# A change to a kernel

A Trainium2 kernel in raw Bass. Each change is traced through the code before it is run; then its result is given, and at the end why.

## The inputs

From the reference program:

~~~python
D_MODEL = 2048
BATCH = 1
SEQ = 256
DEPTH = 1
D_MIX = D_MODEL
HG_DK = 128
HG_DV = 128
HG_WIDTH = D_MIX // 2
HG_HEADS = HG_WIDTH // HG_DV
HG_QK = HG_HEADS * HG_DK
GDN_DK = 128
GDN_DV = 128
GDN_WIDTH = D_MIX - HG_WIDTH
GDN_HEADS = GDN_WIDTH // GDN_DV
GDN_QK = GDN_HEADS * GDN_DK
CONV_K = 4
CHUNK = 64
D_FF = 4 * D_MODEL
N_MOD = 6
EPS = 1e-6
HG_COLS = 2 * HG_QK + 2 * HG_WIDTH
GDN_CONV_CH = 2 * GDN_QK + GDN_WIDTH
GDN_COLS = GDN_CONV_CH + GDN_WIDTH + 2 * GDN_HEADS
IN_COLS = HG_COLS + GDN_COLS
HEAD_DIM = 64
Q_BLOCK = 128
RMS_EPS = 1e-6
MASK_VALUE = -1e30
ALIBI_MAX_EXP = 8.0
FOX_HEADS = 7
NSA_HEADS = 8
NSA_KV_GROUPS = 2
NSA_CMP_LEN = 32
NSA_CMP_STRIDE = 16
NSA_SEL_BLOCK = 64
NSA_TOP_N = 16
NSA_WINDOW = 512
NSA_FORCE_SCORE = 1e4
DIL_CONFIGS = ((128, 1), (512, 4), (2048, 16))
DIL_HEADS_PER_GROUP = 3
DIL_HEADS = DIL_HEADS_PER_GROUP * len(DIL_CONFIGS)
DIFF_HEADS = 4
DIFF_QK_DIM = 64
DIFF_V_DIM = 2 * DIFF_QK_DIM
NSA_KV = NSA_KV_GROUPS * HEAD_DIM
def setup_inputs(seed=0):
    out = dict(first_inputs(seed))
    for name, value in second_inputs(seed + 1).items():
        if name != "x":
            out[name + "_2"] = value
    return out
def setup_inputs(seed=0):
    import zlib
    import numpy as np
    out = dict(_drawn_inputs(seed))
    spreads = {}
    factors = {'post_mix_norm': 3.46,
     'pre_ffn_norm': 3.545,
     'post_ffn_norm': 3.823,
     'hg_norm': 4.441,
     'gdn_norm': 5.573,
     'ada_b_2': 2.953,
     'norm_mix_g_2': 8.0,
     'norm_ffn_g_2': 8.0,
     'fox_f_bias_2': 40.287,
     'nsa_cmp_pos_2': 7.829,
     'diff_lambda_2': 6.421,
     'diff_subln_g_2': 49.244,
     'final_norm_g_2': 21.22}
    for name, (base, spread) in spreads.items():
        noise = np.random.default_rng([zlib.crc32(name.encode()), seed]).standard_normal(out[name].shape)
        drawn = base * np.exp(spread * noise) if base else spread * noise
        out[name] = __import__('jax').numpy.asarray(drawn.astype(out[name].dtype))
    for name, factor in factors.items():
        out[name] = (out[name] * factor).astype(out[name].dtype)
    return out
~~~

## The kernel

This version passes the check below. Parts that the changes do not touch are left out, as marked.

~~~python
from contextlib import ExitStack
import numpy as np
import concourse.bass as bass
from concourse import mybir
ALU = mybir.AluOpType
ACT = mybir.ActivationFunctionType
AX = mybir.AxisListType
F32 = mybir.dt.float32
F32R = mybir.dt.float32r
I32 = mybir.dt.int32
P = 128
SEQ = 256
TT = SEQ // P
D = 2048
KT = D // P
NMOD = 6 * KT
EPS = 1e-6
RING = 2
HALVES = 2
TURN = 8
KG = 4
# ... lines 22 to 27 stand in the diff
VEC_AT = {}
for _name, _rows in VEC_PARTS:
    VEC_AT[_name] = sum(r for n, r in VEC_PARTS[:len(VEC_AT)])
N_VEC = sum(r for _, r in VEC_PARTS)
C_BADA = VEC_AT["b_ada"]
C_PREMIX, C_POSTMIX, C_PREFFN, C_POSTFFN = (VEC_AT["norms"] + 16 * n for n in range(4))
C_HGNORM, C_GDNNORM, C_LB = (VEC_AT["norms"] + n for n in (64, 65, 66))
# ... lines 35 to 38 left out
class Chain:
    def __init__(self, sem):
        self.sem, self.n = sem, 0
    def mark(self, ins):
        self.n += 1
        ins.then_inc(self.sem, 1)
        return self.n
    def link(self, eng, ins):
        eng.wait_ge(self.sem, self.mark(ins))
class Core:
    pass
def bcast(ap, n, axis=1):
    a = ap.unsqueeze(axis)
    return a.to_broadcast(list(a.shape[:axis]) + [n] + list(a.shape[axis + 1:]))
# ... lines 53 to 75 left out
        at = slice(half * rows, (half + 1) * rows)
# ... lines 77 to 92 left out
def level_mask(nc, core, pool, mask, low, n):
    L = LEVELS[n]
# ... lines 95 to 113 left out
def add_bias(nc, core, which, chunk, chunks, bank=ADA_BANK):
    at, n = NT * chunk, NT * chunks
# ... lines 116 to 124 left out
        ins = nc.tensor.matmul(core.ps[FOLD * g:FOLD * (g + 1), bank, column:column + NT * chunks], core.fold[:],
                               parts[:, :, g], start=True, stop=True, skip_group_check=True)
    return ins
class Ada:
    def __init__(self, ctx, nc, core, parts, turns, slots=ASLOTS, ring=None, acc=None, folded=True, rows=None):
        self.slots, self.landed, self.folded = slots, core.ada_landed[slots], folded
        self.nc, self.core, self.turns = nc, core, turns
# ... lines 132 to 153 left out
        at, first = next((at, first) for of, first, _, at in self.groups if of == which)
# ... lines 155 to 159 left out
    def load_when_free(self, queue, i, q):
        steps = KT * self.per_turn
        queue.wait_ge(self.core.ada_steps, i * steps + (KT * self.chunks0 + AK * (q - self.slots + 1)))
# ... lines 163 to 173 left out
    def step(self, dve, i, s):
        nc, core, n = self.nc, self.core, self.per_turn
        c, k = s // KT, s % KT
        which = self.parts[c][1]
        if s == 0:
            if self.folded:
                dve.wait_ge(core.ada_sums_ready, i * n + self.chunks0)
            else:
                dve.wait_ge(core.ada_sums_taken, i * n + (self.chunks0 + 1))
        q = c * AGROUPS + k // AK
        if k % AK == 0:
            dve.wait_ge(self.landed[q % self.slots],
                        i * (16 * self.per_slot) + 16 * (self.landed0 + q // self.slots + 1))
        w = self.ring[:, q % self.slots, k % AK, :]
        acc = self.acc[:, c, k % 2, :]
        number = core.c_act[:, KT * which + k:KT * which + k + 1]
        if k < 2:
            ins = nc.vector.tensor_scalar(acc, w, number, None, ALU.mult)
        else:
            dve.wait_ge(core.ada_steps, i * (KT * n) + (KT * (self.chunks0 + c) + k - 1))
            ins = nc.vector.scalar_tensor_tensor(out=acc, in0=w, scalar=number, in1=acc, op0=ALU.mult,
                                                 op1=ALU.add)
        ins.then_inc(core.ada_steps, 1)
        if k == KT - 1:
            dve.wait_ge(core.ada_steps, i * (KT * n) + KT * (self.chunks0 + c + 1))
            added = nc.vector.tensor_tensor(self.acc[:, c, 0, :], self.acc[:, c, 0, :], self.acc[:, c, 1, :], ALU.add)
            if not self.folded:
                added.then_inc(core.ada_sums_ready, 1)
                return
            added.then_inc(core.ada_folds, 1)
            dve.wait_ge(core.ada_folds, i * (2 * n) + (2 * (self.folds0 + c) + 1))
            nc.vector.transpose(self.acc[:, c, 1, :], self.acc[:, c, 0, :]).then_inc(core.ada_folds, 1)
            dve.wait_ge(core.ada_folds, i * (2 * n) + (2 * (self.folds0 + c) + 2))
            row = self.rows[:, bass.ds(self.row(i, c), 1), :].rearrange("p a b -> p (a b)")
            nc.vector.tensor_reduce(row, self.acc[:, c, 1, :].rearrange("p (b j) -> p b j", j=FOLD), AX.X, ALU.add
                                    ).then_inc(core.ada_sums_ready, 1)
    def sum_part(self, pe, i, c, bank=ADA_BANK):
        nc, core = self.nc, self.core
# ... lines 212 to 222 left out
        nc, core, chunks = self.nc, self.core, self.turns * self.per_turn
        pe.wait_ge(core.ada_sums_ready, self.chunks0 + chunks)
        for which, first, n, at in self.groups:
# ... lines 226 to 254 left out
    at, sums = NT * chunk, NT * PE_CHUNKS.index(chunk)
# ... lines 256 to 268 left out
        ins = nc.scalar.activation(core.hT[:, k, :], core.hT[:, k, :], ACT.Identity, bias=core.mod[:, 0, k:k + 1])
    return ins
SUMS_SETUP = 0
def phase_setup(nc, core, t, ada):
# ... lines 273 to 276 left out
    sq_ready, sums_ready, root_ready = core.norm_sems
    with ExitStack() as ctx:
        x_in, vec_in, c_in, small_in, ones_done, ident_done, vec_t, c_t, x_t, x_free, made = (
            ctx.enter_context(nc.semaphore(n)) for n in
# ... lines 281 to 406 left out
        def _(dve):
            v = core.dve
            def steps(first, end):
# ... lines 410 to 463 left out
        ins = nc.tensor.matmul(core.ps[:, bank, 0:SEQ], core.ones[:], squares(k), start=(k == 0), stop=(k == KT - 1),
                               skip_group_check=True)
# ... lines 466 to 468 left out
        self.nc, self.core, self.link, self.squares, self.ready = nc, core, link, squares, ready
        self.points, self.sum_point = points, sum_point
        self.last = max(points)
# ... lines 472 to 488 left out
        self.nc, self.core, self.link = nc, core, link
        self.squares = lambda k: squares(k, 1)[:, 0, :]
# ... lines 491 to 521 left out
    def __init__(self, nc, core, link, at, square_points, sum_points, gained=None, points=None, sum_point=None):
        self.nc, self.core, self.link, self.at, self.gained = nc, core, link, at, gained
# ... lines 524 to 530 left out
    def squares(self, k):
        return self.core.big[:, self.at + k, :]
# ... lines 533 to 567 left out
    def __init__(self, nc, core, link, gain, which, shift, scale, x_squares, y_squares=None, y=None, y_gain=None,
                 y_gate=None, last_y=None):
        self.nc, self.core, self.link, self.last_y = nc, core, link, last_y
        self.gain, self.which, self.shift, self.scale = gain, which, shift, scale
# ... lines 572 to 579 left out
        link = self.link
# ... lines 581 to 603 left out
        nc, core, v = self.nc, self.core, self.core.dve
# ... lines 605 to 616 left out
        nc, core, link, hT = self.nc, self.core, self.link, self.core.hT
# ... lines 618 to 654 left out
        self.nc, self.core, self.c = nc, core, c
# ... lines 656 to 669 left out
        self.dst, self.squares = dst, squares
    def on_act(self, act, i):
        first = i * (2 * NT) + NT * self.c
        for nt in range(NT):
            self.take_rest(act, i, nt, self.dst[:, first + nt, :])
        for nt in range(NT):
# ... lines 676 to 678 left out
        for nt in range(NT):
# ... lines 680 to 685 left out
        nc, core = self.nc, self.core
        for nt in range(NT):
            self.take_rest(act, i, nt, self.sums[:, nt, :])
        for nt in range(NT):
            self.wait_added(act, i, nt)
            nc.scalar.activation(self.sums[:, nt, :], self.sums[:, nt, :], ACT.Relu).then_inc(core.relu_steps, 1)
        for nt in range(NT):
# ... lines 693 to 697 left out
        for nt in range(NT):
# ... lines 699 to 713 left out
        for nt in range(NT):
            self.tile_done(dve, i, self.c, nt)
            v.mark(self.add_to_x(i, nt, self.main(self.c, nt)))
        for nt in range(NT):
# ... lines 718 to 724 left out
        for nt in range(NT):
            act.wait_ge(self.gate_used, i * NT + (nt + 1))
            self.take_rest(act, i, nt, self.gate[:, nt, :])
        for nt in range(NT):
# ... lines 729 to 731 left out
        for nt in range(NT):
# ... lines 733 to 738 left out
        for nt in range(NT):
# ... lines 740 to 742 left out
        for nt in range(NT):
            self.add_main(dve, i, nt, self.sums[:, nt, :])
        for nt in range(NT):
# ... lines 746 to 750 left out
def phase_split_product(nc, core, name, following, last_step, evictions=None, ada=None, ada_turns=None, entry=None,
# ... lines 752 to 767 left out
    with ExitStack() as ctx:
# ... lines 769 to 771 left out
        ada = Ada(ctx, nc, core, ada, with_ada, ring=ring) if ada else None
# ... lines 773 to 802 left out
        def empty(eng, which, i, c):
# ... lines 804 to 809 left out
            on, step = last_step
# ... lines 811 to 822 left out
        def _(act):
# ... lines 824 to 827 left out
            def high(i, q):
# ... lines 829 to 896 left out
        def _(dve):
# ... lines 898 to 934 left out
            done, last = 0, st.turns - 1
            if entry:
# ... lines 937 to 947 left out
                done = 1
            elif late:
# ... lines 950 to 957 left out
                done = 1
# ... lines 959 to 976 left out
        def _(pe):
# ... lines 978 to 985 left out
            def group(i, q):
                c = q // per_chunk
                two = with_rests(i, c)
# ... lines 989 to 991 left out
                for n, (ks, nts) in enumerate(batches):
                    for k in ks:
# ... lines 994 to 996 left out
                        for nt in nts:
# ... lines 998 to 1001 left out
                            high = w[:, held, 0, nt * P:(nt + 1) * P]
# ... lines 1003 to 1021 left out
            def turn(i):
                for q in range(st.unit):
# ... lines 1024 to 1030 left out
                    for k in range(KG):
                        c, kt = place(q, k)
                        accs = [acc(c, nt) for nt in range(NT)]
                        first, last = kt == 0, kt == tiles_per_turn // 2 - 1
                        cols = [slice(nt * P, (nt + 1) * P) for nt in range(NT)]
# ... lines 1036 to 1055 left out
            done = 0
            if entry:
                entry.sums(pe)
                turn(0)
                done = 1
# ... lines 1061 to 1085 left out
        self.at, self.order = {}, []
        seen = {"act": 0, "dve": 0}
        for name, engine in uses:
# ... lines 1089 to 1092 left out
        self.emptied = {e: ctx.enter_context(nc.semaphore(f"bank_emptied_{e}")) for e in seen}
    def bank(self, name):
        return self.at[name] % self.COUNT
    def wait_empty(self, pe, name):
        before = self.at[name] - self.COUNT
# ... lines 1098 to 1100 left out
    def wait_filled(self, eng, name):
        eng.wait_ge(self.filled, self.at[name] + 1)
class Ring:
    def __init__(self, ctx, nc, name, banks):
        self.banks, self.order, self.at = banks, [], {}
        self.claimed, self.released = {"act": 0, "dve": 0}, {"act": 0, "dve": 0}
        self.filled = ctx.enter_context(nc.semaphore(f"{name}_filled"))
        self.emptied = {e: ctx.enter_context(nc.semaphore(f"{name}_emptied_{e}")) for e in self.claimed}
    def claim(self, pe, name, engine):
        before = len(self.order) - len(self.banks)
# ... lines 1111 to 1114 left out
        self.at[name] = len(self.order)
# ... lines 1116 to 1119 left out
    def bank(self, name):
        return self.banks[self.at[name] % len(self.banks)]
    def wait_filled(self, eng, name):
        eng.wait_ge(self.filled, self.at[name] + 1)
        return self.bank(name)
# ... lines 1125 to 1128 left out
class Pace:
    def __init__(self, programs):
        self.slot, self.programs = -1, programs
    def until(self, slot):
        while self.slot < slot:
            yield
    def at(self, slot):
# ... lines 1136 to 1142 stand in the diff
LEVEL_SLOT, LEVEL_SLOTS, TURN_STEP_SLOT = 78, 15, 4
ADA_SUM_SLOT, TURN_SUM_SLOT, GATE_SLOT = 28, 18, 28
def phase_in_1(nc, core, w_ada, w_in):
    st = core.streams["in_1"]
    big, ps, hT = core.big, core.ps, core.hT
# ... lines 1148 to 1150 left out
    turn_of = {group * HH: turn for turn, group in enumerate(COLUMN_ORDER)}
    flat = lambda a, n: big[:, a:a + n, :].rearrange("p a b -> p (a b)")
# ... lines 1153 to 1160 left out
    steps = ("sig_ready", "f_ready", "lf_ready", "k_ready", "scanned", "diff_ready", "exp_ready", "prod_ready",
# ... lines 1162 to 1167 left out
    with ExitStack() as ctx:
        s = {n: ctx.enter_context(nc.semaphore(n)) for n in steps}
# ... lines 1170 to 1179 left out
        ada = Ada(ctx, nc, core, [(w_ada, 0, 2 * NT, 1)], LAST, IN_1_ASLOTS, ring,
                  rows=core.mod[:].rearrange("p w n -> p (w n)")[:, 2 * NMOD - LAST * NT * P // FOLD:2 * NMOD].rearrange(
                      "p (c b) -> p c b", c=LAST))
# ... lines 1183 to 1201 left out
        def _(pe):
# ... lines 1203 to 1272 left out
            def mean_squares():
                for n in range(4):
                    yield from pace.until(mean_slot + 2 * n)
                    pe.wait_ge(s["sq_ready"], n + 1)
# ... lines 1277 to 1318 left out
        def _(pool):
# ... lines 1320 to 1324 left out
            for part, first in ((0, 0), (1, 0), (2, HH)):
# ... lines 1326 to 1341 left out
                pool.sem_inc(s["convolved"], 1)
        @block.scalar
        def _(act):
            def high_x(n):
# ... lines 1346 to 1350 left out
                nc.scalar.activation(x[:, tiles, 0, :], hT[:, tiles, :], ACT.Copy).then_inc(core.x_high, 4)
# ... lines 1352 to 1369 left out
            def forget():
                yield from pace.until(38)
                evicted(act, HF)
                nc.scalar.activation(flat(HF, HH), flat(HF, HH), ACT.Sigmoid).then_inc(s["sig_ready"], 1)
# ... lines 1374 to 1415 left out
            def outputs():
                for n in range(4):
                    yield from pace.until(head_slot + 2 * n + 5)
                    bank = for_heads.wait_filled(act, ("o", n))
                    nc.scalar.activation(X[:, 0, 512 * n:512 * n + 512], ps[:, bank, :], ACT.Square
                                         ).then_inc(s["sq_ready"], 1)
                    nc.scalar.activation(hT[:, 2 * n:2 * n + 2, :], ps[:, bank, :], ACT.Copy
                                         ).then_inc(for_heads.releases("act", ("o", n)), 1)
            def roots():
                for n in range(4):
                    yield from pace.until(mean_slot + 2 * n + 5)
                    bank = for_heads.wait_filled(act, ("ss", n))
                    nc.scalar.activation(X[:, 1, 512 * n:512 * n + 512], ps[:, bank, :], ACT.Ln, bias=core.eps[:],
                                         scale=1.0 / P).then_inc(for_heads.releases("act", ("ss", n)), 1)
                yield from pace.until(mean_slot + 13)
                act.wait_ge(for_heads.emptied["act"], for_heads.release_of(("ss", 3)))
                nc.scalar.activation(X[:, 1, :], X[:, 1, :], ACT.Exp, scale=-0.5).then_inc(s["rs_ready"], 1)
                for part in range(2):
                    yield from pace.until(mean_slot + 15 + 2 * part)
                    act.wait_ge(for_heads.emptied["act"], for_heads.release_of(("ssq", 4 * part + 3)))
                    nc.scalar.activation(rooted(part), rooted(part), ACT.Exp, scale=-0.5).then_inc(s["qk_rooted"], 1)
                yield from pace.until(mean_slot + 20)
                evicted(act, HG)
                nc.scalar.activation(flat(HG, HH), flat(HG, HH), ACT.Silu).then_inc(s["silu_ready"], 1)
# ... lines 1440 to 1462 left out
        def _(dve):
            v = core.dve
            def last_factors():
# ... lines 1466 to 1470 left out
                dve.wait_ge(v.sem, v.n)
# ... lines 1472 to 1483 left out
            def forget():
# ... lines 1485 to 1495 left out
                nc.vector.tensor_scalar(k_all, X[:, 0, :], -1.0, 1.0, ALU.mult, ALU.add).then_inc(s["k_ready"], 1)
# ... lines 1497 to 1513 left out
            def level(l):
                L = P if l == 0 else LEVELS[l - 1]
# ... lines 1516 to 1548 left out
            def gated():
                o, silu = hT[:, 0:HH, :].rearrange("p a b -> p (a b)"), flat(HG, HH)
                for m in range(2):
                    yield from pace.until(mean_slot + 17 + m)
                    half = slice(m * 1024, (m + 1) * 1024)
                    if m == 0:
                        dve.wait_ge(s["rs_ready"], 1)
# ... lines 1556 to 1572 left out
                for m in range(2):
                    yield from pace.until(mean_slot + 25 + m)
                    half = slice(m * 1024, (m + 1) * 1024)
                    if m == 0:
                        dve.wait_ge(s["silu_ready"], 1)
                        dve.wait_ge(v.sem, scaled)
# ... lines 1579 to 1625 left out
def phase_gdn(nc, core, w_ada):
    big, ps = core.big, core.ps
    flat = lambda a, n: big[:, a:a + n, :].rearrange("p a b -> p (a b)")
    blocks = lambda a: flat(a, HH).rearrange("p (n t) -> p n t", t=P)
    q_all, k_all = flat(GQ, HH), flat(GK, HH)
    inv_levels = list(reversed(LEVELS))[1:]
    NI = len(inv_levels)
    uses = [(("rows", h), "act") for h in range(2)] + [("columns", "dve")]
    uses += [(("rows", h), "act") for h in range(2, 4)] + [(("kk", n), "dve") for n in range(2)]
    uses += [(("rows", h), "act") for h in range(4, HH)] + [(("kk", n), "dve") for n in range(2, 4)]
    for half in range(2):
        uses += [(("nt", n), "dve") for n in range(2 * half, 2 * half + 2)]
        uses += [(("v", n), "act") for n in range(2 * half, 2 * half + 2)]
# ... lines 1639 to 1651 stand in the diff
        n_dve = {name: banks.order[banks.at[name]][1] for name, e in uses if e == "dve"}
# ... lines 1653 to 1678 stand in the diff
        def _(pool):
            nc.gpsimd.affine_select(out=incl[:], in_=core.ones[:], compare_op=ALU.is_ge, fill=0.0,
                                    base=0, pattern=[[1, P]], channel_multiplier=-1)
            core.pool.link(pool, nc.gpsimd.affine_select(out=strict[:], in_=core.ones[:], compare_op=ALU.is_gt,
# ... lines 1683 to 1691 stand in the diff
            for load in range(8, len(GDN_CHUNKS) * AGROUPS):
                ada.load_when_free(pool, 0, load)
        @block.scalar
        def _(act):
            a = core.act
            nc.scalar.activation(rows[:, 0, :], gates[:, 0, :], ACT.Exp).then_inc(eg_ready, 1)
            nc.scalar.activation(rows[:, 1, 0:P], gates[:, 0, 0:P], ACT.Exp, scale=-1.0, bias=gates[:, 0, P - 1:P]
# ... lines 1699 to 1713 left out
            for n in range(4):
                banks.wait_filled(act, ("v", n))
                nc.scalar.activation(big[:, GV + 2 * n:GV + 2 * n + 2, :], ps[:, banks.bank(("v", n)), :], ACT.Copy
                                     ).then_inc(banks.emptied["act"], 1)
            act.wait_ge(banks.emptied["dve"], n_dve["columns"])
            for n in range(2):
                banks.wait_filled(act, ("kt", n))
                for j in range(4):
                    ins = nc.scalar.activation(KTOK[:, 4 * n + j, :], quad_ps(("kt", n))[:, j, :], ACT.Copy,
                                               scale=pc[:, 5, 4 * n + j:4 * n + j + 1])
                ins.then_inc(banks.emptied["act"], 1)
# ... lines 1725 to 1732 stand in the diff
                    nc.scalar.activation(flat(GG, HH), flat(GG, HH), ACT.Silu).then_inc(silu_ready, 1)
                    nc.scalar.preload_act_table_set("natural_log")
            for name, dst in (("vn0", VN[:, 0:HH, :]), ("s", S), ("vn1", VN[:, HH:2 * HH, :])):
                for n in range(2):
                    banks.wait_filled(act, (name, n))
                    nc.scalar.activation(dst[:, 4 * n:4 * n + 4, :], quad_ps((name, n)), ACT.Copy
                                         ).then_inc(banks.emptied["act"], 1)
            for n in range(4):
# ... lines 1741 to 1748 stand in the diff
                                            ACT.Ln, bias=core.eps[:], scale=1.0 / P))
            act.wait_ge(a.sem, a.n)
            for n in range(4):
                nc.scalar.activation(GB[:, 512 * n:512 * n + 512], GB[:, 512 * n:512 * n + 512], ACT.Exp, scale=-0.5
                                     ).then_inc(rs_ready, 1)
        @block.tensor
        def _(pe):
            def fill(name, parts):
                banks.wait_empty(pe, name)
                for out, lhsT, rhs, start, stop in parts:
                    ins = nc.tensor.matmul(out, lhsT, rhs, start=start, stop=stop)
                ins.then_inc(banks.filled, 1)
            def fill_turned(name, sources):
                banks.wait_empty(pe, name)
                for j, s in enumerate(sources):
                    ins = nc.tensor.transpose(quad_ps(name)[:, j, :], s, core.ident[:])
                ins.then_inc(banks.filled, 1)
# ... lines 1766 to 1776 left out
            for j, (of, r, c) in enumerate(((gates, 0, 0), (gates, 0, 1), (gates, 1, 0), (gates, 1, 1), (rows, 0, 1),
                                            (rows, 1, 0))):
                ins = nc.tensor.transpose(ps[:, banks.bank("columns"), j * HH:(j + 1) * HH],
                                          of[:, r, c * P:(c + 1) * P], core.ident[0:HH, 0:HH])
            ins.then_inc(banks.filled, 1)
            fill_rows(2, 4)
            fill_products("kk", k_all, 0, 2)
# ... lines 1784 to 1815 stand in the diff
                fill(("s", n), [(quad_ps(("s", n))[:, j, :], KTOK[:, 4 * n + j, :], VN[:, 4 * n + j, :],
                                 True, True) for j in range(4)])
            for n in range(2):
                pe.wait_ge(banks.emptied["act"], n_act[("s", n)])
                fill(("ks", n), [(quad_ps(("ks", n))[:, j, :], big[:, GK + 4 * n + j, P:SEQ], S[:, 4 * n + j, :],
                                  True, True) for j in range(4)])
# ... lines 1822 to 1828 stand in the diff
            for n in range(4):
                pe.wait_ge(banks.emptied["act"], n_act[("vn1", n // 2)])
                parts = []
                for j in range(2):
                    h = 2 * n + j
                    out = ps[:, banks.bank(("o", n)), j * SEQ:(j + 1) * SEQ]
                    parts += [(out[:, 0:P], VN[:, h, :], QKb[:, 2 * h, :], True, True),
# ... lines 1836 to 1838 left out
            for n in range(4):
                pe.wait_ge(sq_ready, n + 1)
# ... lines 1841 to 1845 left out
        def _(dve):
            v = core.dve
            half_of = lambda a, half: a[:, half * 1024:(half + 1) * 1024]
            NTb, BBb = as_blocks(NT_), as_blocks(BB)
            def distances(first, end):
                for h in range(first, end):
                    dve.wait_ge(banks.emptied["act"], n_act[("rows", h)])
# ... lines 1853 to 1866 left out
            def strict_products(half, masked):
                dve.wait_ge(g1_exp, half + 1)
                for n in range(2 * half, 2 * half + 2):
                    decayed("kk", NT_, n)
                dve.wait_ge(v.sem, masked)
# ... lines 1872 to 1882 stand in the diff
            dve.wait_ge(banks.emptied["dve"], 1)
            nc.vector.scalar_tensor_tensor(out=pc[:, 6, :], in0=pc[:, 3, :], scalar=-1.0, in1=pc[:, 4, :],
                                           op0=ALU.mult, op1=ALU.mult)
            distances(0, 4).then_inc(g1_ready, 1)
# ... lines 1887 to 1923 stand in the diff
                if l == 1:
                    dve.wait_ge(banks.emptied["dve"], n_dve[("qk", 3)])
                    nc.vector.tensor_tensor(as_blocks(QK), as_blocks(QK), bcast(incl[:], 2 * HH), ALU.mult
                                            ).then_inc(qkm_ready, 1)
                if l == 2:
                    dve.wait_ge(eg_bc, 1)
# ... lines 1930 to 1963 stand in the diff
            ada.add_biases(dve)
def phase_swiglu(nc, core, entry, w_ada_2):
    with ExitStack() as ctx:
        gate, sums = (ctx.enter_context(nc.sbuf_tensor(n, [P, NT, SEQ], F32)) for n in ("gate", "up_sums"))
        gate_ready, gate_used = (ctx.enter_context(nc.semaphore(n)) for n in ("gate_ready", "gate_used"))
        nc.vector.sem_inc(gate_used, NT)
# ... lines 1970 to 1988 left out
def phase_write_out(nc, core, link, x_squares, out):
    y = core.big[:, 0:16, :].rearrange("p a b -> p (a b)").rearrange("p (t f) -> p t f", t=TT)
    NB = 2 * KT // NT
    banks = [4, 5, 0, 1, 2, 3, 6, SUMS_COLUMNS]
    blocks = [(t, f) for f in range(KT // NT) for t in range(TT)]
    with ExitStack() as ctx:
        gained, turned, copied_act, copied_dve, stored = (ctx.enter_context(nc.semaphore(n)) for n in (
# ... lines 1996 to 2019 left out
        def _(act):
# ... lines 2021 to 2025 left out
            for n in range(0, NB, 2):
                act.wait_ge(turned, n + 1)
                dst, src, scale = block_of(n)
                nc.scalar.activation(dst, src, ACT.Copy, scale=scale).then_inc(copied_act, 1)
        @block.vector
        def _(dve):
# ... lines 2032 to 2038 left out
            for n in range(1, NB, 2):
                dve.wait_ge(turned, n + 1)
                dst, src, scale = block_of(n)
                nc.vector.tensor_scalar(dst, src, scale, None, ALU.mult).then_inc(copied_dve, 1)
# ... lines 2043 to 2054 left out
FOX, NSA, DIL, DIFF, GROUPS = 7, 8, 9, 4, 2
N_CMP = SEQ // 16 - 1
FAR = 1.0e32
# ... lines 2058 to 2063 left out
def _features(tile, widths, scale=1.0, at=0):
# ... lines 2065 to 2091 left out
    banks = []
# ... lines 2093 to 2102 left out
        at, width, _ = IN_2[2 * i + q // 4]
# ... lines 2104 to 2143 left out
def phase_mixer(nc, core, entry, mix, t, w_ada_2):
    st = core.streams["in_2"]
    g0, x0 = core.split_groups, core.split_phases
    big, ps, tok = core.big, core.ps, tokens(core)
# ... lines 2148 to 2154 left out
    steps = ("iota_done", "dist_f", "causal_done", "evicted", "blocks_ready", "sc_diff", "sc_exp", "p_ready_cmp", "f_z",
# ... lines 2156 to 2160 left out
    with ExitStack() as ctx:
        s = {n: ctx.enter_context(nc.semaphore(n)) for n in steps}
# ... lines 2163 to 2168 left out
        S = sb("scores", [P, 2, 4, PAIRED])
# ... lines 2170 to 2196 left out
        def _(pe):
# ... lines 2198 to 2271 left out
            def pack(n):
                start = PACK_SLOTS[n]
                kind, maps, _, _ = packs[n]
                for m in range(0, len(maps), 2):
# ... lines 2276 to 2278 left out
                    two = maps[m:m + 2]
# ... lines 2280 to 2292 left out
                blocks = 3 * len(maps)
# ... lines 2294 to 2738 left out
        self.nc, self.core = nc, core
        self.squared, self.summed, self.rooted, self.scaled = squared, summed, root, scaled
        flat = lambda at: core.big[:, at:at + DIFF, :].rearrange("p a b -> p (a b)")
        self.squares, self.roots = flat(squares_at), flat(roots_at)
# ... lines 2743 to 2758 left out
        self.nc.scalar.activation(self.roots, self.roots, ACT.Exp, scale=-0.5).then_inc(self.rooted, 1)
# ... lines 2760 to 2778 left out
        core = Core()
        sb = lambda name, shape, dt=F32: ctx.enter_context(nc.sbuf_tensor(name, shape, dt))
        sem = lambda name: ctx.enter_context(nc.semaphore(name))
        core.ps = ctx.enter_context(nc.psum_tensor("accumulators", [P, 8, 512], F32))
        core.xT = sb("x_t", [P, KT, SEQ])
        core.hT = sb("h_t", [P, KT, SEQ])
        core.big = sb("wide", [P, 64, SEQ])
        core.ring = sb("weights", [P, RING, KG, CW])
        core.rows_ring = core.ring[:].rearrange("p s k n -> p s (k n)").rearrange("p s (k n) -> p s k n", n=2 * CW)
        core.cols = sb("small_vectors", [P, N_VEC])
        core.mod = sb("modulation", [P, 2, NMOD])
        core.c_act = sb("c_act", [P, 2 * KT])
        core.aff = sb("affine", [P, 1, KT])
        core.rs = sb("inv_rms", [P, SEQ])
        core.ident, core.ones = (sb(n, [P, P]) for n in ("ident", "ones"))
        core.pick = sb("pick", [HH, HH, P])
        core.eps, core.one = sb("eps", [P, 1]), sb("one", [P, 1])
        core.fold = sb("fold", [P, FOLD])
        core.used = sem("weights_used")
# ... lines 2798 to 2836 left out
            def step(eng, i, tile, acc):
                k = i * (2 * NT) + tile
                squares.square(k, acc)
                return nc.scalar.activation(dst[:, k, :], acc, ACT.Copy)
            return step
        def add_to_x(gate):
            def step(eng, i, tile, acc):
                k = i * (2 * NT) + tile
                x = core.xT[:, bass.ds(k, 1), :].rearrange("p a b -> p (a b)")
                return nc.vector.scalar_tensor_tensor(out=x, in0=acc, scalar=core.mod[:, 1, bass.ds(k + gate, 1)],
                                                      in1=x, op0=ALU.mult, op1=ALU.add)
# ... lines 2848 to 2921 left out
~~~

## The check

Each version is built for the chip and then run in the instruction-level simulator with its race detector on. The run must end, and the outputs must be finite and agree with the reference within bounds. A version can fail by a data race, a semaphore race, a deadlock, NaN or inf, wrong values, a read of memory that it has not written, or a refusal by the build. The simulator fills memory that was never written with NaN and refuses most reads of bytes that still belong to an earlier tile. The race detector takes semaphore waits and drains, with what follows from them, as order. Queue order serves between TensorE's matmuls and transposes, except in the row-tile case below; on another engine it does not order a compute instruction's write after an earlier compute instruction's read, whatever the distance. It also counts as data races, when nothing orders them, two engines on one PSUM bank and 32-partition quadrant, reads included; two matmuls from different row tiles of one tiling mode into one bank and quadrant; and two Pool instructions in which different Q7 cores both read or both write the same 16 partitions, the cores being counted from each operand's start partition. A wait on an engine's compute instruction covers its earlier compute instructions. Most reads of SBUF or PSUM bytes last written under another tensor's name are refused, padding included.

## Change 1, to the kernel above

~~~diff
--- before.py
+++ after.py
@@ -22,6 +22,7 @@
 CW = 512
 NT = CW // P
 HH = 8
+HP = P // 2
 LEVELS = [64, 32, 16, 8, 4, 2, 1]
 HQ, HF, HI, HG, GQ, GK, GV, GG = range(0, 64, 8)
 VEC_PARTS = [("b_ada", 96), ("norms", 82), ("conv", 96), ("b_ada_2", 96), ("norms_2", 49), ("pos", 64)]
@@ -1136,7 +1137,9 @@
         self.slot = slot
         for program in self.programs:
             next(program, None)
-GDN_CHUNKS, FRONT_STEPS = (15, 16, 17), 6
+GDN_CHUNKS = (15, 16, 17)
+LEVEL_STEPS = (2, 2, 2, 2, 2)
+STEPS_BEFORE_KEYS, STEPS_BEFORE_OUTPUTS = 5, 2
 AFTER_REFILL = {2: (2, 3), 3: (4,), 4: (5,), 5: (6, 7), 6: (8,), 7: (9,)}
 X_HIGH_SLOTS = {0: (0,), 3: (1,), 6: (2,), 22: (3,)}
 X_LOW_SLOTS = {0: (0,), 3: (1,), 8: (2,), 23: (3,)}
@@ -1639,13 +1642,11 @@
     uses += [(("kt", n), "act") for n in range(2)]
     for l in range(NI):
         uses += [(("p", l, n), "act") for n in range(4)]
-        for n in range(4):
-            uses += [(("d", l, n), "dve")] if l < NI - 1 else []
-            uses += [(("dt", l, n), "dve")]
+        uses += [(("d", l, n), "dve") for n in range(4)]
         uses += [(("qk", n), "dve") for n in range(4)] if l == 0 else []
     uses += [(("vn0", n), "act") for n in range(2)] + [(("s", n), "act") for n in range(2)]
     uses += [(("ks", n), "dve") for n in range(2)] + [(("vn1", n), "act") for n in range(2)]
-    uses += [(("o", n), "act") for n in range(4)] + [(("ss", n), "act") for n in range(4)]
+    uses += [(("o", n), "dve") for n in range(4)] + [(("ss", n), "act") for n in range(4)]
     with ExitStack() as ctx:
         banks = Banks(ctx, nc, uses)
         n_act = {name: banks.order[banks.at[name]][1] for name, e in uses if e == "act"}
@@ -1653,26 +1654,33 @@
         sem = lambda n: ctx.enter_context(nc.semaphore(n))
         silu_ready, eg_ready, \
             g1_ready, g1_exp, nt_ready, tu_ready, r0_ready, eg_bc, qd_ready, sq_ready, \
-            rs_ready, r1_ready, qkm_ready = (sem(n) for n in (
+            rs_ready, r1_ready, qkm_ready, cleared = (sem(n) for n in (
                 "silu_gg_ready", "eg_ready", "g1_ready", "g1_exp", "nt_ready", "tu_ready", "r0_ready",
-                "eg_bc", "qd_ready", "sq_ready", "rs_ready", "r1_ready", "qkm_ready"))
+                "eg_bc", "qd_ready", "sq_ready", "rs_ready", "r1_ready", "qkm_ready", "inverse_cleared"))
         W = ctx.enter_context(nc.sbuf_tensor("gdn_work", [P, 5, HH * SEQ], F32))
         G1, QK, NT_, GB, BB = (W[:, n, :] for n in range(5))
         rows = ctx.enter_context(nc.sbuf_tensor("gdn_rows", [HH, 2, SEQ], F32))
         gates = core.gates[:].rearrange("p (a t) -> p a t", a=2)
         pc = ctx.enter_context(nc.sbuf_tensor("gdn_token_cols", [P, 8, HH], F32))
         C0, C1, C2, C3 = 0, 8, 16, 24
-        T, U, P1 = blocks(C0), blocks(C1), blocks(C2)
+        squares = lambda a: flat(a, HH // 2).rearrange("p (n t) -> p n t", t=HP)
+        T, UD, P1 = squares(C0), squares(C0 + HH // 2), squares(C2)
+        U, VN = blocks(C1), blocks(C2)
         KTOK, QD = blocks(C3)[:, 0:HH, :], blocks(C3)[:, HH:2 * HH, :]
-        R, VN = blocks(C0), blocks(C2)
+        value = lambda c, h: big[:, GV + h, c * P:(c + 1) * P]
         S = G1.rearrange("p (n t) -> p n t", t=P)[:, 0:HH, :]
         incl, strict = (ctx.enter_context(nc.sbuf_tensor(n, [P, P], F32)) for n in ("incl", "strict"))
         low_mask = ctx.enter_context(nc.sbuf_tensor("low_mask", [P, len(LEVELS), P], F32))
+        low_square, up_square = (ctx.enter_context(nc.sbuf_tensor(n, [P, len(LEVELS), HP], F32)) for n in (
+            "low_square", "up_square"))
+        ident_square = ctx.enter_context(nc.sbuf_tensor("ident_square", [P, HP], F32))
         ada = Ada(ctx, nc, core, [(w_ada, 0, chunk, 1) for chunk in GDN_CHUNKS], 1)
-        steps, points = KT * len(GDN_CHUNKS) - FRONT_STEPS, 4 * NI
         block = ctx.enter_context(nc.Block())
         quad = lambda a, n: a[:, 4 * n:4 * n + 4, :]
         quad_ps = lambda name: ps[:, banks.bank(name), :].rearrange("p (n t) -> p n t", t=P)
+        half_ps = lambda name, n: quad(ps[:, banks.bank(name), :].rearrange("p (n t) -> p n t", t=HP), n)
+        EDGES = (slice(0, HP), slice(HP, P))
+        TOP, LOW = EDGES
         as_blocks = lambda a: a.rearrange("p (n t) -> p n t", t=P)
         made = {}
         @block.gpsimd
@@ -1683,9 +1691,16 @@
                                                          fill=0.0, base=0, pattern=[[1, P]], channel_multiplier=-1))
             made["strict"] = core.pool.n
             ada.first_loads(pool)
-            for n in reversed(range(len(LEVELS))):
+            for edge in EDGES:
+                core.pool.link(pool, nc.gpsimd.tensor_copy(up_square[edge, 1:, :], core.up_mask[edge, 1:, edge]))
+            for n in reversed(range(1, len(LEVELS))):
                 level_mask(nc, core, pool, low_mask, 1, n)
+                for edge in EDGES:
+                    core.pool.link(pool, nc.gpsimd.tensor_copy(low_square[edge, n, :], low_mask[edge, n, edge]))
                 made[n] = core.pool.n
+                if n == len(LEVELS) - 1:
+                    nc.gpsimd.memset(U[LOW, :, TOP], 0.0).then_inc(cleared, 1)
+                    pool.wait_ge(cleared, 1)
                 if n in (4, 2):
                     for load in range(4 + (4 - n), 6 + (4 - n)):
                         ada.load_when_free(pool, 0, load)
@@ -1725,8 +1740,15 @@
             for l in range(NI):
                 for n in range(4):
                     banks.wait_filled(act, ("p", l, n))
-                    nc.scalar.activation(quad(P1, n), quad_ps(("p", l, n)), ACT.Copy
+                    rows_of = LOW if l == NI - 1 else slice(0, P)
+                    nc.scalar.activation(quad(P1, n)[rows_of], half_ps(("p", l, n), 0)[rows_of], ACT.Copy
                                          ).then_inc(banks.emptied["act"], 1)
+                    if l in (2, 3):
+                        if l + n == 2:
+                            act.wait_ge(banks.emptied["act"], n_act[("v", 3)])
+                        for h in (2 * n, 2 * n + 1):
+                            nc.scalar.activation(value(l - 2, h), value(l - 2, h), ACT.Copy,
+                                                 scale=pc[:, l, h:h + 1]).then_inc(r0_ready, 1)
                 if l == 0:
                     nc.scalar.activation(GB, GB, ACT.Exp).then_inc(eg_bc, 1)
                 if l == 1:
@@ -1741,8 +1763,6 @@
                 banks.wait_filled(act, ("o", n))
                 pso = ps[:, banks.bank(("o", n)), :]
                 nc.scalar.activation(BB[:, 512 * n:512 * n + 512], pso, ACT.Square).then_inc(sq_ready, 1)
-                nc.scalar.activation(core.hT[:, HH + 2 * n:HH + 2 * n + 2, :], pso, ACT.Copy
-                                     ).then_inc(banks.emptied["act"], 1)
             for n in range(4):
                 banks.wait_filled(act, ("ss", n))
                 a.mark(nc.scalar.activation(GB[:, 512 * n:512 * n + 512], ps[:, banks.bank(("ss", n)), :],
@@ -1784,32 +1804,47 @@
             fill_rows(4, HH)
             fill_products("kk", k_all, 2, 4)
             NTb = as_blocks(NT_)
+            def in_quad(n):
+                return [(j, 4 * n + j) for j in range(4)]
             for half in range(2):
                 for n in range(2 * half, 2 * half + 2):
                     pe.wait_ge(nt_ready, n + 1)
-                    fill_turned(("nt", n), [NTb[:, 4 * n + j, :] for j in range(4)])
+                    fill(("nt", n), [(half_ps(("nt", n), 0)[e, j, :], NTb[e, m, e], core.ident[e, e], True, True)
+                                     for j, m in in_quad(n) for e in EDGES])
                 for n in range(2 * half, 2 * half + 2):
                     fill_turned(("v", n), [big[:, GV + 2 * n + j // 2, (j % 2) * P:(j % 2 + 1) * P] for j in range(4)])
             for n in range(2):
                 fill_turned(("kt", n), [big[:, GK + 4 * n + j, 0:P] for j in range(4)])
             for l in range(NI):
                 for n in range(4):
-                    pe.wait_ge(tu_ready, 4 * l + n + 1)
-                    fill(("p", l, n), [(quad_ps(("p", l, n))[:, j, :], NTb[:, 4 * n + j, :], T[:, 4 * n + j, :],
-                                        True, True) for j in range(4)])
+                    if l == 0:
+                        pe.wait_ge(tu_ready, n + 1)
+                    else:
+                        pe.wait_ge(banks.emptied["dve"], n_dve[("d", l - 1, n)])
+                    p = half_ps(("p", l, n), 0)
+                    if l < NI - 1:
+                        fill(("p", l, n), [(p[e, j, :], NTb[e, m, e], T[e, m, :], True, True)
+                                           for j, m in in_quad(n) for e in EDGES])
+                    else:
+                        fill(("p", l, n), [(p[LOW, j, :], NTb[TOP, m, LOW], T[TOP, m, :], True, True)
+                                           for j, m in in_quad(n)])
                 for n in range(4):
                     pe.wait_ge(banks.emptied["act"], n_act[("p", l, n)])
+                    d, dt = half_ps(("d", l, n), 0), half_ps(("d", l, n), 1)
                     if l < NI - 1:
-                        fill(("d", l, n), [(quad_ps(("d", l, n))[:, j, :], U[:, 4 * n + j, :], P1[:, 4 * n + j, :],
-                                            True, True) for j in range(4)])
-                    fill(("dt", l, n), [(quad_ps(("dt", l, n))[:, j, :], P1[:, 4 * n + j, :], U[:, 4 * n + j, :],
-                                         True, True) for j in range(4)])
+                        fill(("d", l, n), [(d[e, j, :], UD[e, m, :], P1[e, m, :], True, True)
+                                           for j, m in in_quad(n) for e in EDGES]
+                             + [(dt[e, j, :], P1[e, m, :], UD[e, m, :], True, True)
+                                for j, m in in_quad(n) for e in EDGES])
+                    else:
+                        fill(("d", l, n), [(dt[TOP, j, :], P1[LOW, m, :], UD[LOW, m, :], True, True)
+                                           for j, m in in_quad(n)])
                 if l == 0:
                     fill_products("qk", q_all, 0, 4)
-            pe.wait_ge(tu_ready, 4 * NI + 4)
-            pe.wait_ge(r0_ready, 1)
+            pe.wait_ge(r0_ready, 2 * HH)
             for n in range(2):
-                fill(("vn0", n), [(quad_ps(("vn0", n))[:, j, :], U[:, 2 * (4 * n + j), :], R[:, 4 * n + j, :],
+                pe.wait_ge(banks.emptied["dve"], n_dve[("d", NI - 1, 2 * n + 1)])
+                fill(("vn0", n), [(quad_ps(("vn0", n))[:, j, :], U[:, 2 * (4 * n + j), :], value(0, 4 * n + j),
                                    True, True) for j in range(4)])
             for n in range(2):
                 pe.wait_ge(banks.emptied["act"], n_act[("vn0", n)])
@@ -1822,7 +1857,7 @@
             for n in range(2):
                 pe.wait_ge(r1_ready, n + 1)
                 fill(("vn1", n), [(quad_ps(("vn1", n))[:, j, :], U[:, 2 * (4 * n + j) + 1, :],
-                                   R[:, HH + 4 * n + j, :], True, True) for j in range(4)])
+                                   value(1, 4 * n + j), True, True) for j in range(4)])
             pe.wait_ge(qd_ready, 1)
             pe.wait_ge(qkm_ready, 1)
             QKb = as_blocks(QK)
@@ -1872,11 +1907,15 @@
                 for n in range(2 * half, 2 * half + 2):
                     dve.wait_ge(banks.emptied["dve"], n_dve[("kk", n)])
                     nc.vector.tensor_tensor(quad(NTb, n), quad(NTb, n), quad(BBb, n), ALU.mult).then_inc(nt_ready, 1)
-            nc.vector.tensor_copy(T, bcast(core.ident[:], 2 * HH))
-            v.mark(nc.vector.tensor_copy(U, bcast(core.ident[:], 2 * HH)))
+            def columns_of(a, L, high):
+                return a.rearrange("p n (b two l) -> p n b two l", two=2, l=L)[:, :, :, high, :]
+            def mask_of(squares_of, m, L, high, edge=slice(0, P)):
+                at = squares_of[edge, m, :].rearrange("p (b two l) -> p b two l", two=2, l=L)[:, :, high, :]
+                return bcast(at.bitcast(I32), 4)
+            v.link(dve, nc.vector.tensor_tensor(ident_square[:], core.ident[:, TOP], core.ident[:, LOW], ALU.add))
+            nc.vector.tensor_copy(T, bcast(ident_square[:], 2 * HH))
+            v.mark(nc.vector.tensor_copy(UD, bcast(ident_square[:], 2 * HH)))
             identities = v.n
-            for step in range(4):
-                ada.step(dve, 0, step)
             banks.wait_filled(dve, "columns")
             nc.vector.tensor_copy(pc[:, 0:6, :], ps[:, banks.bank("columns"), 0:6 * HH].rearrange(
                 "p (a h) -> p a h", a=6)).then_inc(banks.emptied["dve"], 1)
@@ -1887,37 +1926,39 @@
             dve.wait_ge(core.pool.sem, made["strict"])
             masked = mask_betas(0)
             distances(4, 5)
-            ada.step(dve, 0, 4)
-            ada.step(dve, 0, 5)
             strict_products(0, masked)
             distances(5, HH).then_inc(g1_ready, 1)
             masked = mask_betas(1)
             strict_products(1, masked)
             dve.wait_ge(v.sem, identities)
             dve.wait_ge(core.pool.sem, made[len(LEVELS) - 1])
+            last = len(LEVELS) - 1
             for n in range(4):
                 banks.wait_filled(dve, ("nt", n))
-                nc.vector.copy_predicated(quad(T, n), bcast(low_mask[:, len(LEVELS) - 1, :].bitcast(I32), 4),
-                                          quad_ps(("nt", n))).then_inc(banks.emptied["dve"], 1)
-                nc.vector.copy_predicated(quad(U, n), bcast(core.up_mask[:, len(LEVELS) - 1, :].bitcast(I32), 4),
-                                          quad(NTb, n)).then_inc(tu_ready, 1)
-            for l, L in enumerate(inv_levels):
+                nc.vector.copy_predicated(columns_of(quad(T, n), 1, 0), mask_of(low_square, last, 1, 0),
+                                          columns_of(half_ps(("nt", n), 0), 1, 0)).then_inc(banks.emptied["dve"], 1)
+                for edge in EDGES:
+                    ins = nc.vector.copy_predicated(columns_of(quad(UD, n)[edge], 1, 1),
+                                                    mask_of(up_square, last, 1, 1, edge),
+                                                    columns_of(quad(NTb, n)[edge, :, edge], 1, 1))
+                ins.then_inc(tu_ready, 1)
+            done = 0
+            def sum_steps(n):
+                nonlocal done
+                for step in range(done, done + n):
+                    ada.step(dve, 0, step)
+                done += n
+            for l, L in enumerate(inv_levels[:-1]):
                 m = LEVELS.index(L)
                 dve.wait_ge(core.pool.sem, made[m])
                 for n in range(4):
-                    dve.wait_ge(tu_ready, 4 * l + n + 1)
-                    if l < NI - 1:
-                        banks.wait_filled(dve, ("d", l, n))
-                        nc.vector.copy_predicated(quad(T, n), bcast(low_mask[:, m, :].bitcast(I32), 4),
-                                                  quad_ps(("d", l, n))).then_inc(banks.emptied["dve"], 1)
-                    banks.wait_filled(dve, ("dt", l, n))
-                    nc.vector.copy_predicated(quad(U, n), bcast(core.up_mask[:, m, :].bitcast(I32), 4),
-                                              quad_ps(("dt", l, n))).then_inc(banks.emptied["dve"], 1)
-                    dve.wait_ge(banks.emptied["dve"], n_dve[("dt", l, n)])
-                    dve.sem_inc(tu_ready, 1)
-                    point = 4 * l + n
-                    for step in range(steps * point // points, steps * (point + 1) // points):
-                        ada.step(dve, 0, FRONT_STEPS + step)
+                    banks.wait_filled(dve, ("d", l, n))
+                    nc.vector.copy_predicated(columns_of(quad(T, n), L, 0), mask_of(low_square, m, L, 0),
+                                              columns_of(half_ps(("d", l, n), 0), L, 0))
+                    nc.vector.copy_predicated(columns_of(quad(UD, n), L, 1), mask_of(up_square, m, L, 1),
+                                              columns_of(half_ps(("d", l, n), 1), L, 1)
+                                              ).then_inc(banks.emptied["dve"], 1)
+                    sum_steps(LEVEL_STEPS[l])
                 if l == 0:
                     for n in range(4):
                         decayed("qk", QK, n)
@@ -1930,34 +1971,39 @@
                     nc.vector.tensor_tensor(QD, big[:, GQ:GQ + HH, P:SEQ],
                                             GB.rearrange("p (h t) -> p h t", t=SEQ)[:, :, P:SEQ], ALU.mult
                                             ).then_inc(qd_ready, 1)
-            dve.wait_ge(banks.emptied["act"], n_act[("v", 3)])
-            for c in range(2):
-                for h in range(HH):
-                    ins = nc.vector.tensor_scalar(R[:, c * HH + h, :], big[:, GV + h, c * P:(c + 1) * P],
-                                                  pc[:, 2 + c, h:h + 1], None, ALU.mult)
-            ins.then_inc(r0_ready, 1)
-            dve.wait_ge(r0_ready, 1)
+            dve.wait_ge(cleared, 1)
+            for n in range(4):
+                dve.wait_ge(banks.emptied["dve"], n_dve[("d", NI - 2, n)])
+                for edge in EDGES:
+                    nc.vector.tensor_copy(quad(U, n)[edge, :, edge], quad(UD, n)[edge])
+            for n in range(4):
+                banks.wait_filled(dve, ("d", NI - 1, n))
+                nc.vector.tensor_copy(quad(U, n)[TOP, :, LOW], half_ps(("d", NI - 1, n), 1)[TOP]
+                                      ).then_inc(banks.emptied["dve"], 1)
+            sum_steps(STEPS_BEFORE_KEYS)
+            dve.wait_ge(r0_ready, 2 * HH)
             for n in range(2):
                 banks.wait_filled(dve, ("ks", n))
                 for j in range(4):
                     h = 4 * n + j
-                    ins = nc.vector.scalar_tensor_tensor(out=R[:, HH + h, :], in0=quad_ps(("ks", n))[:, j, :],
-                                                         scalar=pc[:, 6, h:h + 1], in1=R[:, HH + h, :],
+                    ins = nc.vector.scalar_tensor_tensor(out=value(1, h), in0=quad_ps(("ks", n))[:, j, :],
+                                                         scalar=pc[:, 6, h:h + 1], in1=value(1, h),
                                                          op0=ALU.mult, op1=ALU.add)
                 ins.then_inc(banks.emptied["dve"], 1)
                 dve.wait_ge(banks.emptied["dve"], n_dve[("ks", n)])
                 dve.sem_inc(r1_ready, 1)
+            sum_steps(STEPS_BEFORE_OUTPUTS)
             o = core.hT[:, HH:2 * HH, :].rearrange("p a b -> p (a b)")
             quarters = [slice(512 * n, 512 * n + 512) for n in range(4)]
             dve.wait_ge(silu_ready, 1)
             for n, at in enumerate(quarters):
-                dve.wait_ge(banks.emptied["act"], n_act[("o", n)])
-                v.mark(nc.vector.scalar_tensor_tensor(
-                    out=o[:, at], in0=o[:, at], scalar=core.cols[:, C_GDNNORM:C_GDNNORM + 1], in1=flat(GG, HH)[:, at],
-                    op0=ALU.mult, op1=ALU.mult))
-            gated = v.n - 3
+                dve.wait_ge(sq_ready, n + 1)
+                nc.vector.scalar_tensor_tensor(
+                    out=o[:, at], in0=ps[:, banks.bank(("o", n)), :], scalar=core.cols[:, C_GDNNORM:C_GDNNORM + 1],
+                    in1=flat(GG, HH)[:, at], op0=ALU.mult, op1=ALU.mult).then_inc(banks.emptied["dve"], 1)
+            sum_steps(KT * len(GDN_CHUNKS) - done)
             for n, at in enumerate(quarters):
-                dve.wait_ge(v.sem, gated + n)
+                dve.wait_ge(banks.emptied["dve"], n_dve[("o", n)])
                 dve.wait_ge(rs_ready, n + 1)
                 v.mark(nc.vector.tensor_tensor(o[:, at], o[:, at], GB[:, at], ALU.mult))
             dve.wait_ge(v.sem, v.n)
~~~

### Trace

1. Hunks, in order.
 - Constants: `HP = 64`, `LEVEL_STEPS`, `STEPS_BEFORE_*`; `FRONT_STEPS` goes.
 - `uses`: `d` and `dt` share one bank; `o` moves from act to dve.
 - Buffers: T, UD, P1 become 64-wide squares; U and VN stay full blocks; R goes, replaced by `value` in `big[GV]`; new `low_square`, `up_square`, `ident_square`, semaphore `cleared`.
 - Pool: copies masks into squares, zeroes `U[LOW, :, TOP]`, drops level 0.
 - ACT: P1 from half banks, scales values in place with `r0_ready`; the `hT` copy of `o` goes.
 - PE: half-array matmuls and new waits.
 - DVE: identities, predicated copies, ada steps, U assembly, keys, gated output.

2. Storage. T is `flat(0,4)`, 1024 floats or 16 squares; UD is rows 4..7; U is rows 8..15; P1 is rows 16..19, inside VN (16..23). Does ACT's `vn0` copy overwrite P1 too early? P1's last PE reader is `("d", 5, n)`, issued before `vn0`; matmuls complete in order, so `wait_filled(act, ("vn0", n))` covers it. New SBUF is 1792 + 1792 + 256 bytes per partition, which is small; the total cannot be formed.

3. Bank order. NI is 6 (2,4,8,16,32,64). `uses` lists p×4, d×4, then qk at l=0; PE fills p(l,0..3), d(l,0..3), then qk. DVE empties d(0,0..3), qk, d(1..4), then d(5) after the loop, then ks, then o. ACT's order is p, vn0, s, vn1. Up to `ss`, each engine's increments match its list, so `n_act` and `n_dve` hold.

4. Row tiles. For `p[e, j, :]` from `NTb[e, m, e]`, TOP reads partitions 0..63 and writes quadrants 0,1; LOW writes quadrants 2,3. Could two row tiles meet in one bank and quadrant? Not within `nt`, `p`, `d` for l<5. At l=5, p goes only from TOP rows to LOW output, and dt only from LOW rows to TOP output. An earlier tenant of the bank is separated by `wait_empty`, which follows its evacuation. The pairs are disjoint or ordered. Every matmul of `nt`, `p` and `d` starts and stops alone; the Trainium skill's PSUM page says `first_mm` clears bits, not data, so packed groups with no accumulation survive.

5. Algebra. NTb holds the transpose of N, so p = N·T, d = UDᵀ·P1 = T·N·T, and dt is its transpose. For L ≤ 32 every masked block lies inside a 64-square. `columns_of(.., L, 0)` takes the even column blocks for T, with the low mask choosing rows; odd ones for UD. At L=64: p[LOW] = N21·T11, dt[TOP] = T11ᵀ·N21ᵀ·T22ᵀ, which is exactly U[TOP, LOW]. The `nt` matmul with `ident[e,e]` transposes. At l=5 only written halves are read: ACT reads `half_ps(...)[LOW]`, PE reads `P1[LOW]`, DVE reads `half_ps(..,1)[TOP]`.

6. Who writes U? Pool zeroes LOW×TOP; DVE copies both diagonals after `dve.wait_ge(cleared, 1)`, and TOP×LOW from dt. PE's `vn0` n=0 waits n_dve[("d",5,1)], whose increment follows all eight diagonal copies and copies 0 and 1. Blocks 0..7 are used for n=0, as `2*(4n+j)` reaches 6 and odd 7. For n=1 it waits on ("d",5,3). All written.

7. Removed `tu_ready` waits on DVE. Is the write to T at level l ordered after DVE's write at l-1? `wait_filled(d(l,n))` follows PE's p loop, which waited `n_dve[("d", l-1, n)]`; at l=0 the chain runs through `tu_ready` n+1. The T copy has no increment of its own, but the later UD copy has one and covers it. PE reads of T and UD end before `filled`. ACT rewriting P1 at l waits p(l,n), after d(l-1,*) on PE. The identities are covered by `v.sem`.

8. Pool. `up_square` copies are linked; is `low_square`'s read of `low_mask` ordered after `level_mask`? The body of lines 95 to 113 is left out; it receives `pool`, and `made[n]` was taken right after it from `core.pool.n`. Nothing printed shows a missing wait. The LOW copies start at partition 64, so cores 0..3 serve 64..127 where full-width operations use cores 4..7; each copy is linked, and the memset sits after a link and before `pool.wait_ge(cleared, 1)`. The Trainium skill's warning about consecutive Pool instructions is met on printed lines. DVE reads only m ≥ 1, after `made[m]`. Index 0 is never read.

9. Operand legality. `columns_of` yields partition, n, b, l: three free dimensions; the mask's broadcast has the same [P,4,b,l]. The mask, data and output start at the same partition (0, or 64 for LOW). `ident[:, TOP] + ident[:, LOW]` gives an identity in each half, and `v.link` waits before it is broadcast. ACT reading PSUM and writing SBUF from partition 64 is allowed.

10. Ada steps and deadlock. `sum_steps(LEVEL_STEPS[l])` stands inside the n loop: 8 per level, 40 after five, then 5, 2 and the remaining 1, total 48. Pool at n=4 issues loads 4,5 and at n=2 loads 6,7; AK and ASLOTS are not printed, and loads 4.. after `first_loads` suggest 4 slots; if the groups are of 4, they need 4, 8, 12 and 16 steps. DVE has 8 steps after l=0 (made[6], made[5]) and 16 after l=1 (made[4], set before loads 4,5). Level l=2 needs made[3], so loads 4,5 are satisfied. l=4 needs made[1], past load 7; 32 steps may be done by then. With groups of 4, steps 24.. need load 6, issued beside l=3, whose made[2] comes before it. With groups of 4, step 32 needs load 8, after the loop, wanting 20. No cycle.

11. Values in place. ACT at l=2 scales chunk 0 with `pc[:, 2]`, at l=3 chunk 1 with `pc[:, 3]`; n=0..3 covers h=0..7. The `l + n == 2` wait fires at l=2, n=0 first, covering ACT's own v copies. pc was written before ACT's `columns` wait. `r0_ready` reaches 16 = `2 * HH`; PE and DVE wait for all. DVE then adds ks into `value(1,h)` and `r1_ready` gates `vn1`.

12. Output. ACT squares an o bank, then DVE waits `sq_ready` n+1 and reads the same bank: ordered. The `o` bank is released only by DVE, hence after both. DVE's second pass waits n_dve[("o", n)] and `rs_ready`. PE's ss fills may wait on DVE's o release, which needs only squares and silu, both earlier; no cycle. One input is PSUM, the other SBUF.

13. Forecast. No fault follows from printed lines. The riskiest new access is Pool's partition-64 mask copy and memset around `level_mask`, closed by `core.pool.link` and `pool.wait_ge(cleared, 1)`; the unseen tail of `level_mask` and the space total leave some doubt. A pass is expected.

Verdict before the run: it passes the check (chance of passing: 83 in 100).

### Result

The version passed the check. It also gave the right result on a Trainium2 chip.

## Why change 1 passed

A near version failed with a data race:

~~~text
RaceCondition: Serialization hazard (Pool instruction with Q7 core 0 writing SBUF partitions 64-79 then Pool instruction with Q7 core 4 writing SBUF partitions 64-79): the earlier instruction is Pool instruction #229 and engine Pool is only synchronized with Pool instructions through #228 when the current instruction issues; two Q7 cores both reading, or both writing, the same 16 SBUF partitions at the same time can corrupt data and hang the Pool engine (seen on trn2 hardware). Make the Pool engine wait for the earlier instruction's completion before it issues the current one.
Earlier instruction:
[cut]
~~~

From that version to this one:

~~~diff
--- before.py
+++ after.py
@@ -1701,4 +1701,5 @@
                 if n == len(LEVELS) - 1:
                     nc.gpsimd.memset(U[LOW, :, TOP], 0.0).then_inc(cleared, 1)
+                    pool.wait_ge(cleared, 1)
                 if n in (4, 2):
                     for load in range(4 + (4 - n), 6 + (4 - n)):
~~~

The easiest break is Pool's `nc.gpsimd.memset(U[LOW, :, TOP], 0.0).then_inc(cleared, 1)`. Its operand starts at partition 64, so Q7 core 0 writes partitions 64-79. The loop goes on to `level_mask` for the next level. An instruction there whose operand starts at partition 0 has core 4 write 64-79. Program order on Pool does not hold core 4 back.

`pool.wait_ge(cleared, 1)` closes this: Pool issues nothing further until the memset has completed. DVE's own `dve.wait_ge(cleared, 1)` does not hold Pool back. The other partition-64 Pool writes that the change adds, the `LOW` passes of the two `tensor_copy` loops, each go through `core.pool.link`, which waits at once.

The near version lacks only that Pool wait, and its run reports core 0 then core 4 writing 64-79, with Pool synchronized through #228 while the earlier instruction is #229. Instruction #229 is the memset: the copy before it is linked, and the one added line, which waits for the memset, removes the fault. The later one is likely the first full-width write in `level_mask`, whose body is left out.

The deciding rule comes from the message: two Q7 cores writing the same 16 partitions need a completion wait between them. The Trainium skill's GPSIMD reference states the related point that consecutive Pool instructions are no barrier between cores.

The trace in hindsight. The forecast was right. Step 8 decided it: it counted cores from partition 64, found cores 0..3 serving 64..127 against 4..7, and set the memset between a link and `pool.wait_ge(cleared, 1)`. Step 13 named the same access as the riskiest.

The recounts agree: 1792 + 1792 + 256 bytes, 40 + 5 + 2 + 1 = 48 steps, 16 increments of `r0_ready`.

Step 8 left the inside of `level_mask` open, and step 2 the space total; the pass settles both for this build. Step 10 rested on a guess of 4 slots and groups of 4, as `AK` and the slot count are not printed; the pass settles that no deadlock occurs, not the guessed values.

To carry over. When a change adds a Pool instruction whose operand starts at a partition other than 0, count its Q7 cores from that start, and check that Pool itself waits for its completion before the next Pool instruction in which other cores write the same 16 partitions. A wait on another engine does not serve.
